# A change to a kernel

A Trainium2 kernel in Tile. Each change is traced through the code before it is run; then its result is given, and at the end why.

## The inputs

From the reference program:

~~~python
D_MODEL = 4096
BATCH = 1
SEQ = 256
DEPTH = 1
N_BRANCHES = 2
POOL_WIDTH = D_MODEL // 2
CONV_WIDTH = D_MODEL // 2
POOL_WINDOWS = (2, 4, 8, 16)
N_POOL_GROUPS = len(POOL_WINDOWS)
POOL_GROUP_DIM = POOL_WIDTH // N_POOL_GROUPS
CONV_K = 3
NORM_EPS = 1e-6
SPLIT_SIZES = (POOL_WIDTH, POOL_WIDTH, CONV_WIDTH, CONV_WIDTH, CONV_WIDTH, CONV_WIDTH,
               N_BRANCHES * D_MODEL)
PROJ_WIDTH = sum(SPLIT_SIZES)
SPLIT_POINTS = tuple(int(v) for v in np.cumsum(SPLIT_SIZES)[:-1])
kernel_name = "hybrid_pool_shortconv_gated_merge"
_drawn_inputs = setup_inputs
def setup_inputs(seed: int = 0) -> dict:
    key = jax.random.key(seed)
    ks = jax.random.split(key, 11)
    d = D_MODEL
    x = jax.random.normal(ks[0], (BATCH, SEQ, d), jnp.float32)
    norm_w = 1.0 + 0.02 * jax.random.normal(ks[1], (DEPTH, d), jnp.float32)
    w_in = jax.random.normal(ks[2], (DEPTH, d, PROJ_WIDTH), jnp.float32) * d ** -0.5
    pool_w = jax.random.normal(ks[3], (DEPTH, N_POOL_GROUPS, POOL_GROUP_DIM, POOL_GROUP_DIM), jnp.float32) * POOL_GROUP_DIM ** -0.5
    pool_scale = 1.0 + 0.1 * jax.random.normal(ks[4], (DEPTH, POOL_WIDTH), jnp.float32)
    conv_w = jax.random.normal(ks[5], (DEPTH, CONV_K, CONV_WIDTH), jnp.float32) * CONV_K ** -0.5
    conv_b = 0.02 * jax.random.normal(ks[6], (DEPTH, CONV_WIDTH), jnp.float32)
    gate_b = 0.02 * jax.random.normal(ks[7], (DEPTH, N_BRANCHES, d), jnp.float32)
    w_branch = jax.random.normal(ks[8], (DEPTH, N_BRANCHES, POOL_WIDTH, d), jnp.float32) * POOL_WIDTH ** -0.5
    w_out = jax.random.normal(ks[9], (DEPTH, d, d), jnp.float32) * d ** -0.5
    final_norm_w = 1.0 + 0.02 * jax.random.normal(ks[10], (d,), jnp.float32)
    return {"x": x, "norm_w": norm_w, "w_in": w_in, "pool_w": pool_w,
            "pool_scale": pool_scale, "conv_w": conv_w, "conv_b": conv_b,
            "gate_b": gate_b, "w_branch": w_branch, "w_out": w_out,
            "final_norm_w": final_norm_w}
def setup_inputs(seed=0):
    import zlib
    import numpy as np
    out = dict(_drawn_inputs(seed))
    spreads = {}
    factors = {'norm_w': 3.857, 'conv_b': 40.237, 'gate_b': 8.0, 'final_norm_w': 8.125, 'pool_scale': 8.0}
    for name, (base, spread) in spreads.items():
        noise = np.random.default_rng([zlib.crc32(name.encode()), seed]).standard_normal(out[name].shape)
        drawn = base * np.exp(spread * noise) if base else spread * noise
        out[name] = __import__('jax').numpy.asarray(drawn.astype(out[name].dtype))
    for name, factor in factors.items():
        out[name] = (out[name] * factor).astype(out[name].dtype)
    return out
~~~

## The kernel

This version passes the check below. Parts that the changes do not touch are left out, as marked.

~~~python
from collections import deque
from contextlib import ExitStack
import concourse.bass as bass
import concourse.tile as tile
from concourse import mybir
from concourse._compat import with_exitstack
from concourse.masks import make_identity
F32 = mybir.dt.float32
F32R = mybir.dt.float32r
BF16 = mybir.dt.bfloat16
AF = mybir.ActivationFunctionType
ALU = mybir.AluOpType
P = 128
T = 256
D = 4096
HALF = D // 2
NU = 1024
NH = 512
EPS = 1e-6
WINDOWS = (2, 4, 8, 16)
KB = 256
ND, NS, NB = 8, 6, 2
CELLS = 15
NRAW = 3
AHEAD = 4
TICK = 6
WARM = 18
TAIL = 3
SIX5 = "PPPPPSPSPSPSPSPS"
FIRST = (0, 1, 8, 2, 9, 3, 10, 11, 4, 12, 13, 5, 14, 6, 15, 7)
OPENED = 12
SIX4 = "PPPPSPSPSPSPSPSP"
SEVEN3 = "PPPSPSPSPSPSPSPS"
EIGHT3 = "PPPSSPSPSPSSPSPS"
EIGHT = "PSPSPSPSPSPSPSPS"
NINE = "PSPSPSPSSPSPSSPS"
HOST = "PPPBPPMMPSPSSPSSPSS"
OUT3 = "PSPSPSPSPSPSSPPP"
B0 = "PPPPSPSP"
B1 = "PSPSPSPP"
B1_LAST = "PSPPSPPP"
@with_exitstack
def hybrid_block(ctx: ExitStack, tc: tile.TileContext, x, xc, prm, rows_in, w_in, pool_w, w_branch, w_out, out):
    nc = tc.nc
    xf, of = x[0], out[0]
    gate_b, final_w = rows_in[0:2], rows_in[2]
    pin = tc.keep_in_program_order
    def act(dst, src, func=AF.Copy, **kw):
        return pin(nc.scalar.activation(dst, src, func, **kw))
    def tt(dst, a, b, op):
        return pin(nc.vector.tensor_tensor(out=dst, in0=a, in1=b, op=op))
    def mul(dst, a, b):
        return tt(dst, a, b, ALU.mult)
    def add(dst, a, b):
        return tt(dst, a, b, ALU.add)
    def sub(dst, a, b):
        return tt(dst, a, b, ALU.subtract)
    def stt(dst, a, s, b, op0, op1, **kw):
        return pin(nc.vector.scalar_tensor_tensor(out=dst, in0=a, scalar=s, in1=b, op0=op0, op1=op1, **kw))
    def load(dst, src):
        return pin(nc.sync.dma_start(dst, src))
    def feed(dst, src):
        return pin(nc.scalar.dma_start(dst, src))
    def move(dst, src):
        return pin(nc.gpsimd.dma_start(dst, src))
    def gather(dst, src):
        return pin(nc.gpsimd.dma_start(dst, src, accum_op=ALU.add))
    const = ctx.enter_context(tc.tile_pool(name="const", bufs=1))
    PSUM = bass.MemoryType.PSUM
    psum = ctx.enter_context(tc.tile_pool(name="psum", bufs=1, space=PSUM))
    dram = ctx.enter_context(tc.tile_pool(name="dram", bufs=1, space=bass.MemoryType.DRAM))
    def sb(name, shape, dt=F32):
        return const.tile(shape, dt, name=name)
    arena = sb("arena", [P, (4 * ND + 7 * NS + 8 * (NB - 1)) * KB], F32R)
    ring = sb("ring", [P, CELLS, 2, NH], F32R)
    raw = sb("raw", [P, NRAW, 2 * NU])
    E = sb("E", [P, 2, NU])
    Y = sb("Y", [P, 2, NU])
    sa = sb("sa", [P, 8, P])
    ident = sb("ident", [P, P])
    par = sb("par", [P, 112])
# ... lines 82 to 85 left out
    PE_ = [[psum.tile([P, NH], F32, name=f"sums{t}{n}") for n in range(2)] for t in range(2)]
    PF = [psum.tile([P, NH], F32, name=f"shared{i}") for i in range(4)]
    gates_d = dram.tile([2, 4, P, 2, NU], F32, name="gates_d")
    g_d = dram.tile([2, P, 2, NU], F32, name="g_d")
    y_d = dram.tile([2, 2, P, 4, 2, T], F32, name="y_d")
    m_d = dram.tile([4, P, 4, 2, T], F32, name="m_d")
    o_d = dram.tile([3, P, 2, NU], F32, name="o_d")
    xrows = xf.rearrange("(t p) d -> p t d", p=P)
    def norm_col(j):
        return par[:, j:j + 1]
    def tap_col(n, b):
        return par[:, 32 + 16 * n + b:33 + 16 * n + b]
    def bias_col(b):
        return par[:, 80 + b:81 + b]
    def scale_col(b):
        return par[:, 96 + b:97 + b]
    opening = ExitStack()
    ctx.enter_context(opening)
    op = opening.enter_context(tc.tile_pool(name="opening", bufs=1))
    extra = op.tile([P, NS, 2, P], F32R, name="extra")
    bands_open = ExitStack()
    ctx.enter_context(bands_open)
    band_pool = {}
    Q3, Q5, Q6, Q7, A12, A22, A11, A21 = range(8)
    LAST = ("s", NS + NB - 1)
    ninth = {}
    last_pair = {}
    def open_last(dt):
        stack = ExitStack()
        ctx.enter_context(stack)
        pool = stack.enter_context(tc.tile_pool(name="last", bufs=1, side="right"))
        last_pair.update(stack=stack, tile=pool.tile([P, 8 * KB], dt, name="last_pair"))
    open_last(F32R)
    def place(region):
        kind, i = region
        if kind == "p":
            return 4 * KB * i, 4
        if kind == "q":
            return (4 * ND + 14 + 4 * i) * KB, 4
        if i < NS:
            return (4 * ND + 7 * i) * KB, 7
        return (4 * ND + 7 * NS + 8 * (i - NS)) * KB, 8
    class Operand:
        def __init__(self, kind, region):
            self.o, room = place(region)
            n = 4 if kind == "P" else room
            self.kind, self.region, self.n = kind, region, n
            self.ready = False
        @property
        def view(self):
            n = self.n
            if self.region == LAST:
                q = last_pair["tile"][:, 0:n * KB]
            else:
                q = arena[:, self.o:self.o + n * KB]
            return q.rearrange("p (a o c) -> p a o c", a=2, o=n)
        def standing(self, k, t):
            i = (0 if self.kind == "P" else 4) + {(1, 0): 0, (1, 1): 1, (0, 0): 2, (0, 1): 3}[k, t]
            if i == self.n:
                e = extra[:, self.region[1]]
                return e[:, 0], e[:, 1]
            return self.view[:, 0, i], self.view[:, 1, i]
        def entry(self, i):
            if self.kind == "P":
                return (ninth["tile"][:, 0, i], ninth["tile"][:, 1, i]) if i < 4 else (
                    self.view[:, 0, i - 4], self.view[:, 1, i - 4])
            return self.view[:, 0, i], self.view[:, 1, i]
    class Ring:
        def __init__(self):
            self.head, self.live = 0, set()
        def alloc(self, n):
            cells = [(self.head + i) % CELLS for i in range(n)]
            if self.live & set(cells):
                return None
            self.live |= set(cells)
            self.head = (self.head + n) % CELLS
            return cells
        def release(self, cell):
            self.live.remove(cell)
    rg = Ring()
    def runs(cells):
        at = 0
        while at < len(cells):
            n = 1
            while at + n < len(cells) and cells[at + n] == cells[at] + n:
                n += 1
            yield slice(at, at + n), slice(cells[at], cells[at] + n)
            at += n
    def highs(cells, src):
        for i, c in runs(cells):
            act(ring[:, c, 0], src[:, i])
    def lows(cells, src):
        for i, c in runs(cells):
            sub(ring[:, c, 1], src[:, i], ring[:, c, 0].bitcast(F32))
    def high(cell, a=0, b=NH):
        return ring[:, cell, 0, a:b]
    def low(cell, a=0, b=NH):
        return ring[:, cell, 1, a:b]
    def quarters(tile_):
        return tile_.rearrange("p a (b c) -> p (a b) c", c=NH)
    class Step:
        def __init__(self, unit, kind, src=None, op=None, **kw):
            self.unit, self.kind, self.src, self.op = unit, kind, src, op
            self.__dict__.update(kw)
            self.raw = None
            self.prepared = False
            self.pre, self.mid = [], []
        def first(self):
            if self.kind == "B":
                return []
            def rounded(cells):
                self.q = self.raw.rearrange("p (i c) -> p i c", i=4)
                self.cells = cells
                if self in steps[:2]:
                    for i in range(4):
                        if self is steps[0] and i == 0:
                            copy(ring[:, cells[0], 0], self.q[:, 0])
                        else:
                            highs(cells[i:i + 1], self.q[:, i:i + 1])
                else:
                    highs(cells, self.q[:, 0:len(cells)])
            return [(3 if self.kind == "S" else 4, None, rounded)]
        def rest(self):
            if self.kind == "P":
                def rests(_):
                    if self in steps[:2]:
                        for i in range(4):
                            if self is steps[0] and i % 2 == 0:
                                x_low(0, 1 - i // 2)
                            lows(self.cells[i:i + 1], self.q[:, i:i + 1])
                    else:
                        lows(self.cells, self.q)
                return [(None, None, rests)] + self.mid
            if self.kind == "S":
                def added(_):
                    q = self.q
                    add(sums[:, 0:2], q[:, 3:4].to_broadcast([P, 2, NH]), q[:, 1:3])
                    add(sums[:, 2], sums[:, 0], q[:, 2])
                    add(sums[:, 3], sums[:, 2], q[:, 0])
                    lows(self.cells, q[:, 0:3])
                def split(cells):
                    self.sum_cells = cells
                    highs(cells[0:2], sums[:, 0:2])
                    highs(cells[2:4], sums[:, 2:4])
                    lows(cells, sums)
                return [(None, None, added)] + self.mid + [(4, None, split)]
            if self.kind == "B":
                def parts(cells):
                    self.cells = cells
                    highs(cells, quarters(E))
                    lows(cells, quarters(E))
                return [(4, lambda: self.unit.flags.get("base"), parts)]
            def pooled(cells):
                self.pool_cells = cells
                q = quarters(E)[:, 2 * self.g:2 * self.g + 2]
                highs(cells, q)
                lows(cells, q)
            return [(None, None, lambda _: lows(self.cells, self.q)),
                    (2, lambda: self.unit.flags.get(f"pooled{self.g}"), pooled)]
        def groups(self):
            gs = []
            if self is steps[0]:
                for k in (1, 0):
                    for n in (1, 0):
# ... lines 250 to 282 left out
    EB = [("E", t, n) for t in range(2) for n in range(2)]
    FB = [("F", t, n) for t in range(2) for n in range(2)]
    class Join:
        slot, prepared = None, False
    class Unit:
        def __init__(self, name, src, seq, ops, epi, scaled=False, before=None, dst=None):
            self.name, self.scaled, self.before, self.epi, self.dst = name, scaled, before, epi, dst or E
            self.flags = {}
            self.urgent, self.lead = None, 2
            self.pending = deque()
            self.join = Join()
            self.cornered = False
            self.steps = []
            for kind, i in seq:
                self.steps.append(Step(self, kind, src(i), ops[i], toks=(0, 1), halves=(0, 1), final=True,
                                       closing=False))
            self.rotates, self.late = True, False
            self.main = list(self.steps)
            self.main[-1].closing = self.main[-1].kind == "S"
            self.s = any(st.kind == "S" for st in self.steps)
            self.total, self.seen = {}, {}
            for st in self.main:
                if st.kind == "P":
                    for b in EB:
                        self.total[b] = self.total.get(b, 0) + 6
                else:
                    for b in FB + EB:
                        if b != ("E", 1, 0):
                            self.total[b] = self.total.get(b, 0) + 3
        def closed(self, banks):
            return all(self.seen.get(b, 0) == self.total.get(b, 0) for b in banks)
    def bank_of(b):
        kind, t, n = b
        return PF[2 * t + n] if kind == "F" else PE_[t][n]
    def shared(i):
        return PF[i]
    def evacuate(u, t, n):
        kw = dict(scale=rin[:, t:t + 1]) if u.scaled and not u.late else {}
        act(u.dst[:, t, n * NH:(n + 1) * NH], PE_[t][n], **kw)
    CORNER = {("F", 1, 1): 0, ("F", 0, 1): 1, ("F", 0, 0): 2, ("F", 1, 0): 3}
    def copy_corners(u):
        while u.pending and u.join.slot is not None:
            b = u.pending.popleft()
            act(u.join.slot[:, CORNER[b]], bank_of(b))
    def corner_sums(u):
        copy_corners(u)
        if u.cornered or u.pending or u.join.slot is None or not u.closed(FB):
            return
        u.cornered = True
        q = u.join.slot
        add(q[:, 0], q[:, 2], q[:, 0])
        add(q[:, 3], q[:, 0], q[:, 3])
        sub(q[:, 0:2], q[:, 1:2].to_broadcast([P, 2, NH]), q[:, 0::3])
    def combine(u):
        d = u.dst
        if u.s:
            corner_sums(u)
            assert u.cornered
            q = u.join.slot.rearrange("p (n t) c -> p t n c", n=2)
            d4 = d.rearrange("p t (n c) -> p t n c", n=2)
            if u.late:
                for t in range(2):
                    gather(d4[:, t], q[:, t])
            elif u.scaled:
                for t in range(2):
                    stt(d4[:, t], q[:, t], rin[:, t:t + 1], d4[:, t], ALU.mult, ALU.add)
            else:
                add(d4, d4, q)
            u.join.prepared = True
        u.flags["base"] = True
        quiet[0] = now[0] + QUIET
        if u.urgent:
            u.urgent()
    def corners(d):
        def q(t, n):
            return d[:, t, n * NH:(n + 1) * NH]
        act(q(0, 1), shared(0))
        add(q(1, 0), q(0, 1), shared(3))
        add(q(1, 1), q(1, 0), shared(2))
        sub(d[:, :, 0:NH], shared(1).rearrange("p (o n) -> p o n", o=1).to_broadcast([P, 2, NH]),
            d[:, 1].rearrange("p (n c) -> p n c", n=2))
    def transposes(src, done):
        items = []
        for j in range(4):
            def f(j=j):
                for i in range(2):
                    for t in range(2):
                        c = (2 * j + i) * P
                        pin(nc.tensor.transpose(shared(j)[:, i * T + t * P:i * T + (t + 1) * P],
                                                src[:, t, c:c + P], ident))
                done(j)
            items.append(f)
        return items
    def pairs(items):
        return [lambda a=a, b=b: (a(), b()) for a, b in zip(items[::2], items[1::2])]
    def put(dst, src):
        for k in range(2):
            move(dst[:, :, 1 - k], src.rearrange("p (q k) t -> p q k t", k=2)[:, :, k])
    def chan(tile_):
        return tile_.rearrange("p a n -> p (a n)").rearrange("p (b t) -> p b t", t=T)
    def bankview(j):
        return shared(j).rearrange("p (b t) -> p b t", t=T)
    def gap(n):
        return [None] * n
    units = []
    x_regions = [("p", i) for i in range(ND)] + [("s", i) for i in range(NS + NB)]
    def make_ops(kinds):
        return [Operand(k, r) for k, r in kinds]
    x_ops = make_ops([("P" if r[0] == "p" else "S", r) for r in x_regions])
    y_ops = [make_ops([("P", ("p", i)) for i in range(6)] + [("S", ("s", i)) for i in (0, 1)]),
             make_ops([("P", r) for r in (("p", 6), ("p", 7), ("q", 0), ("q", 1), ("q", 2))] +
                      [("S", ("s", i)) for i in (6, 4, 5)])]
    m_ops = make_ops([("P" if r[0] == "p" else "S", r) for r in x_regions])
    def sequence(text, np_, total, both):
        text = [c for c in text if c in "PS"]
        ns = text.count("S")
        assert len(text) == total
        ss = list(range(np_, np_ + ns))
        ps = list(range(np_)) + list(range(np_ + ns, total))
        assert total - np_ - ns <= both
        return [(c, (ss if c == "S" else ps).pop(0)) for c in text]
    def seq_x(text):
        if text is FIRST:
            return [("P", i) for i in FIRST]
        if text is NINE:
            ps, ss = list(range(ND - 1)), list(range(ND, ND + NS + NB)) + [ND - 1]
            return [(c, (ss if c == "S" else ps).pop(0)) for c in text]
        return sequence(text, ND, ND + NS + NB, NB)
    def seq_y(text):
        return sequence(text, 8 - text.count("S"), 8, 0)
    def in_unit(name, col, epi, text, **kw):
        units.append(Unit(name, lambda i: w_in[col // NU, i], seq_x(text), x_ops, epi, scaled=True, **kw))
        units[-1].text = text
        return units[-1]
    def silu_y(late):
        def silu(t):
            act(Y[:, t], Y[:, t], AF.Silu, **(dict(scale=rin[:, t:t + 1]) if late else {}))
        return gap(18 if late else 3) + [lambda: silu(0), None, lambda: silu(1)]
    def rescale(d):
        return gap(18) + [lambda: act(d[:, 0], d[:, 0], scale=rin[:, 0:1]), None,
                          lambda: act(d[:, 1], d[:, 1], scale=rin[:, 1:2])]
    def conv_units(c, first):
        base = 2 * HALF + c * NU
        def b_epi(u):
            def copy(j):
                act(chan(Y)[:, 2 * j:2 * j + 2], bankview(j))
            return gap(6) + transposes(E, copy) + [lambda: move(g_d[c], Y)]
        def c_epi(u):
            def copy(j):
                if j == 3:
                    for i in range(4):
                        act(chan(E)[:, 2 * i:2 * i + 2], bankview(i))
            def taps(j):
                v, y = chan(E)[:, 2 * j:2 * j + 2], chan(Y)
                for i in range(2):
                    b = 2 * j + i
                    kb = 8 * c + b
                    act(y[:, b], v[:, i], AF.Identity, scale=tap_col(2, kb), bias=bias_col(kb))
                for i in range(2):
                    b = 2 * j + i
                    kb = 8 * c + b
                    for s in (1, 2):
                        stt(y[:, b, s:], v[:, i, 0:T - s], tap_col(2 - s, kb), y[:, b, s:], ALU.mult, ALU.add)
            items = gap(6) + pairs(transposes(E, copy)) + gap(1)
            for j, n in enumerate((1, 7, 9, 9)):
                items += gap(n) + [lambda j=j: taps(j)]
            return items + [lambda: move(E, g_d[c])] + gap(6) + [lambda: mul(E, E, Y), lambda: put(y_d[1, c], chan(E))]
        in_unit(f"cz{c}", base + 3 * HALF, lambda u: silu_y(False), FIRST if first else SIX4, dst=Y)
        in_unit(f"cb{c}", base + HALF, b_epi, EIGHT).urgent = lambda: mul(E, E, Y)
        u = in_unit(f"cu{c}", base, lambda u: rescale(Y) + (band_items(0) if c == 0 else []), EIGHT3, dst=Y)
        u.late, u.rotates = True, False
        in_unit(f"cc{c}", base + 2 * HALF, c_epi, EIGHT).urgent = lambda: mul(E, E, Y)
    def pool_units(c):
        u = in_unit(f"pz{c}", HALF + c * NU, lambda u: silu_y(c == 1) + (gap(4) + band_items(1) if c else []),
                    HOST if c else SIX4, dst=Y)
        if c:
            u.late, u.rotates = True, False
        in_unit(f"pu{c}", c * NU, lambda u: [], EIGHT).urgent = lambda: None
    def band_items(c):
        if c == 0:
            pool = bands_open.enter_context(tc.tile_pool(name="bands", bufs=1))
            band_pool.update(cnt=pool.tile([P, 2], F32, name="cnt"),
                             bands=pool.tile([P, 2, T], F32R, name="bands"),
                             edge=pool.tile([P, 2, P], F32R, name="edge"),
                             ic=pool.tile([P, 16], F32, name="ic"))
            for t in range(16):
                pin(nc.gpsimd.memset(band_pool["ic"][:, t:t + 1], 1.0 / (t + 1)))
        cnt, bands, edge = (band_pool[k] for k in ("cnt", "bands", "edge"))
        def scratch(g):
            return sa[:, 4 + 2 * g:6 + 2 * g].rearrange("p o c -> p (o c)")
        def select(q, pattern, base, mult):
            pin(nc.gpsimd.affine_select(out=q, in_=q, pattern=pattern, base=base, channel_multiplier=mult,
                                        compare_op=ALU.is_ge, fill=0.0))
        def trailing():
            for g in range(2):
                w, q = WINDOWS[2 * c + g], scratch(g)[:, 0:P]
                pin(nc.gpsimd.memset(q, 1.0))
                select(q, [[-1, P]], 0, 1)
                select(q, [[1, P]], w - 1, -1)
        def counts():
            for g in range(2):
                pin(nc.vector.tensor_reduce(out=cnt[:, g:g + 1], in_=scratch(g)[:, 0:P], axis=mybir.AxisListType.X,
                                            op=ALU.add))
            pin(nc.vector.tensor_scalar(out=cnt, in0=cnt, scalar1=-1.0, scalar2=None, op0=ALU.mult))
        def leading():
            for g in range(2):
                w, q = WINDOWS[2 * c + g], scratch(g)
                pin(nc.gpsimd.memset(q, 1.0))
                select(q, [[1, T]], 0, -1)
                select(q, [[-1, T]], w - 1, 1)
        def finished():
            for g in range(2):
                w, q = WINDOWS[2 * c + g], scratch(g)
                stt(edge[:, g], ident, -float(w), q[:, 0:P], ALU.mult, ALU.add)
                stt(bands[:, g, 0:P], ident, cnt[:, g:g + 1], q[:, 0:P], ALU.mult, ALU.add)
                pin(nc.vector.tensor_copy(bands[:, g, P:T], q[:, P:T]))
        return [trailing] + gap(4) + [counts, leading] + gap(4) + [finished]
    def band_sums(st):
        c = st.band
        for b in range(8):
# ... lines 503 to 506 left out
            bands, edge = band_pool["bands"], band_pool["edge"]
            pin(nc.tensor.matmul(o, high(c0, *ab), bands[:, g], start=True, stop=False))
            pin(nc.tensor.matmul(o, low(c0, *ab), bands[:, g], start=False, stop=False))
            pin(nc.tensor.matmul(o[:, P:T], high(c1, *ab), edge[:, g], start=False, stop=False))
            pin(nc.tensor.matmul(o[:, P:T], low(c1, *ab), edge[:, g], start=False, stop=True))
        for q in st.cells:
            rg.release(q)
        e = chan(E)
        for i in range(2):
            w = WINDOWS[2 * c + i]
            for j in (2 * i, 2 * i + 1):
                act(e[:, 2 * j:2 * j + 2], bankview(j), scale=1.0 / w)
                mul(e[:, 2 * j:2 * j + 2, 0:w - 1], bankview(j)[:, :, 0:w - 1],
                    band_pool["ic"][:, None, 0:w - 1].to_broadcast([P, 2, w - 1]))
            st.unit.flags[f"pooled{i}"] = True
    def mix(st):
        g = st.g
        for t in range(2):
            o = shared(2 * g + t)
            for k in range(4):
                ab = (k % 2) * T + t * P, (k % 2) * T + (t + 1) * P
                ah, al = high(st.pool_cells[k // 2], *ab), low(st.pool_cells[k // 2], *ab)
                h, l = high(st.cells[k]), low(st.cells[k])
                for i, (a, b) in enumerate(((ah, h), (ah, l), (al, h))):
                    pin(nc.tensor.matmul(o, a, b, start=(k, i) == (0, 0), stop=(k, i) == (3, 2)))
        for q in st.cells + st.pool_cells:
            rg.release(q)
        cs = slice(g * NH, (g + 1) * NH)
        for t in range(2):
            mul(Y[:, t, cs], shared(2 * g + t), Y[:, t, cs])
        if g == 1:
            c = st.c
            def copy(j):
                for i in range(2):
                    b = 2 * j + i
                    act(chan(E)[:, b], bankview(j)[:, i], scale=scale_col(8 * c + b))
            queue.extend(gap(3) + transposes(Y, copy) + [lambda: put(y_d[0, c], chan(E))])
    def gate_unit(n, c):
        def epi(u):
            def bias(t):
                gather(E[:, t], gate_b[n, None, c * NU:(c + 1) * NU].to_broadcast([P, NU]))
            def ninth_in():
                move(sa[:, 4:].rearrange("p o c -> p (o c)"), xc[ND - 1])
            def ninth_scaled():
                for k in range(2):
                    v = sa[:, 6 - 2 * k:8 - 2 * k]
                    act(v, v, scale=norm_col(2 * (ND - 1) + k))
            def ninth_high():
                act(ninth["tile"][:, 0], sa[:, 0:4])
            def ninth_low():
                sub(ninth["tile"][:, 1], sa[:, 0:4], ninth["tile"][:, 0].bitcast(F32))
            pause = gap(12)
            if (n, c) == (0, 0):
                ninth_in()
                pause = [ninth_scaled, None, lambda: sums_s(sa)] + gap(3) + [ninth_high, None, ninth_low] + gap(3)
            return (rescale(E) if u.late else gap(1)) + [lambda: bias(0), lambda: bias(1)] + pause + [
                lambda: act(E[:, 0], E[:, 0], AF.Sigmoid), None,
                lambda: act(E[:, 1], E[:, 1], AF.Sigmoid), lambda: move(gates_d[n, c], E)] + (
                    [lambda: move(Y, gates_d[0, 0])] if (n, c) == (1, 3) else [])
        text = HOST if (n, c) == (0, 0) else SEVEN3 if (n, c) == (1, 3) else NINE
        u = in_unit(f"g{n}_{c}", 6 * HALF + n * D + c * NU, epi, text)
        u.rotates, u.late = False, (n, c) != (1, 3)
    def spare():
        return last_pair["tile"].rearrange("p (a n) -> p a n", a=2)
    def branch_unit(n, c):
        def epi(u):
            if n == 0:
                return gap(8) + [lambda: mul(Y, E, Y)]
            turned = spare() if c < 3 else Y
            def gated():
                mul(E, E, spare())
                if c == 3:
                    last_pair["stack"].close()
                    open_last(F32R)
                    last_pair["again"] = True
            def copy(j):
                act(chan(turned)[:, 2 * j:2 * j + 2], bankview(j))
            def stored():
                put(m_d[c], chan(turned))
                merged[c] = now[0] + STORED
            return [lambda: move(spare(), gates_d[1, c])] + gap(6) + [gated, lambda: add(E, E, Y), None,
                lambda: c < 3 and move(Y, gates_d[0, c + 1])] + gap(3) + pairs(transposes(E, copy)) + [stored]
        text = (B1_LAST if c == 3 else B1) if n else B0
        u = Unit(f"b{n}_{c}", lambda i: w_branch[n, c, i], seq_y(text), y_ops[n], epi)
        u.urgent, u.lead, u.rotates = (lambda: None), 3, False
        units.append(u)
    merged = {}
    def out_unit(c):
        cs = slice(c * NU, (c + 1) * NU)
        def start():
            move(Y[:, 0], final_w[None, cs].to_broadcast([P, NU]))
        def epi(u):
            def row(t):
                gather(E[:, t], xrows[:, t, cs])
            def square(t):
                act(Y[:, 1], E[:, t], AF.Square, accum_out=ossq[:, t, c:c + 1])
            return gap(1) + [lambda: row(0), lambda: row(1)] + gap(14) + [
                lambda: square(0), lambda: square(1),
                lambda: mul(E, E, Y[:, 0:1].to_broadcast([P, 2, NU])), lambda: move(o_d[c], E)]
        text = (SIX5, EIGHT, EIGHT, OUT3)[c]
        units.append(Unit(f"o{c}", lambda i: w_out[c, i], seq_x(text), m_ops, epi, before=start))
    def sums_s(st):
        sub(st[:, Q5], st[:, A21], st[:, A22])
        sub(st[:, Q6], st[:, Q5], st[:, A11])
        sub(st[:, Q7], st[:, A11], st[:, A21])
        add(st[:, Q3], st[:, A12], st[:, Q6])
    def copy(dst, src):
        return pin(nc.vector.tensor_copy(dst, src))
    def x_fill(o, st):
        sums_s(st)
        copy(o.view[:, 0], st[:, 0:o.n])
        sub(o.view[:, 1], st[:, 0:o.n], o.view[:, 0].bitcast(F32))
        o.ready = True
    class Fill:
        def __init__(self, o, src, free, ready):
            self.o, self.free, self.ready, self.src = o, free, ready, src
            self.at = self.st = None
            self.phase = self.due = 0
        def fetch(self, st):
            self.at, self.st = now[0], st
            move(st[:, 4:8].rearrange("p o c -> p (o c)"), self.src)
        def advance(self, force):
            o, q = self.o, self.st[:, 0:self.o.n] if self.o.kind == "S" else self.st[:, 4:8]
            if not force and (now[0] < self.due or (self.phase != 1 and now[0] < quiet[0])):
                return False
            if self.phase == 0 and o.kind == "S":
                sums_s(self.st)
                self.phase, self.due = 1, now[0] + 4
            elif self.phase < 2:
                act(o.view[:, 0], q)
                self.phase, self.due = 2, now[0] + 1
            else:
                sub(o.view[:, 1], q, o.view[:, 0].bitcast(F32))
                o.ready = True
                fills.remove(self)
            return True
    stages = [sa]
    fills = deque()
    now, quiet = [0], [0]
    LANDING, STORED, QUIET = 8, 7, 5
    def pop_fill(force=None):
        now[0] += 1
        for f in list(fills):
            if f.at is not None and f.free() and (now[0] >= f.at + LANDING or f.o is force):
                if f.advance(f.o is force):
                    break
        used = [f.st for f in fills if f.at is not None]
        nxt = next((f for f in fills if f.at is None), None)
        if nxt is None or not nxt.ready():
            return
        st = next((q for q in stages if not any(q is u for u in used)), None)
        if st is not None:
            nxt.fetch(st)
    conv_units(0, True)
    conv_units(1, False)
    for c in range(2):
        pool_units(c)
    for c_ in range(4):
        for n_ in range(2):
            gate_unit(n_, c_)
    last_x = units[-1]
# ... lines 668 to 672 left out
    def insert(u, c, owner):
        ms = [Step(owner, "M", pool_w[2 * c + g], g=g, c=c) for g in range(2)]
        main = list(u.main)
        u.steps = [Step(owner, "B", band=c) if k == "B" else ms.pop(0) if k == "M" else main.pop(0)
                   for k in u.text]
    names = {u.name: u for u in units}
    insert(names["pz1"], 0, names["pu0"])
# ... lines 680 to 684 left out
    for o in x_ops + y_ops[0] + y_ops[1] + m_ops:
        o.left = sum(1 for s in steps if s.op is o)
    def freed(o):
        if o.region == LAST:
            return lambda: "again" in last_pair
        return lambda: all(p.left == 0 for p in o.prev)
    warm = op.tile([P, 2 * P], BF16, name="warm")
# ... lines 692 to 694 left out
    for _ in range(WARM):
        pin(nc.tensor.matmul(shared(3)[:, 0:2 * P], warm[:, 0:P], warm, start=True, stop=True))
    def rstd_of(q, r, name):
        a = q.shape[1]
        m = sb(f"{name}_m", [P, a])
        s = sb(f"{name}_s", [P, a])
        pin(nc.vector.tensor_reduce(out=m, in_=q, axis=mybir.AxisListType.X, op=ALU.add))
        pin(nc.vector.tensor_scalar(out=m, in0=m, scalar1=1.0 / D, scalar2=EPS, op0=ALU.mult, op1=ALU.add))
        act(s, m, AF.Sqrt)
        pin(nc.vector.reciprocal(out=r, in_=s))
        mul(m, m, r)
        stt(m, m, -0.5, r, ALU.mult, ALU.mult)
        stt(r, m, 1.5, r, ALU.add, ALU.mult)
    def fetch_rows(c):
        (move if c else load)(E, xrows[:, :, c * NU:(c + 1) * NU])
    def square(c):
        q = E
        act(q[:, 0], q[:, 0], AF.Square, accum_out=ssq[:, 0, c:c + 1])
        stt(q[:, 1], q[:, 1], 1.0, q[:, 1], ALU.mult, ALU.mult, accum_out=ssq[:, 1, c:c + 1])
    first_order = FIRST
    xt = Y.rearrange("p a n -> p (a n)").rearrange("p (s o c) -> p s o c", s=4, c=P)
    def fetch_x(j):
        q, src = xt[:, j % 4].rearrange("p o c -> p (o c)"), xc[first_order[j]]
        if j:
            load(q, src)
        else:
            load(q[:, 0:2 * P], src[:, 0:2 * P])
            feed(q[:, 2 * P:], src[:, 2 * P:])
    staged = [j for j in range(16) if x_ops[first_order[j]].kind == "S"]
    def x_low(j, k):
        i, s = first_order[j], slice(2 - 2 * k, 4 - 2 * k)
        o = x_ops[i]
        stt(o.view[:, 1, s], xt[:, j % 4, s], norm_col(2 * i + k), o.view[:, 0, s].bitcast(F32),
            ALU.mult, ALU.subtract)
    def x_direct(j):
        i = first_order[j]
        o, q = x_ops[i], xt[:, j % 4]
        for k in (1, 0):
            s = slice(2 - 2 * k, 4 - 2 * k)
            act(o.view[:, 0, s], q[:, s], scale=norm_col(2 * i + k))
        if j:
            for k in (1, 0):
                x_low(j, k)
        o.ready = True
    def x_scale(j):
        i = first_order[j]
        q = xt[:, j % 4]
        for k in range(2):
            act(sa[:, 6 - 2 * k:8 - 2 * k], q[:, 2 - 2 * k:4 - 2 * k], scale=norm_col(2 * i + k))
    def x_sums(j):
        o = x_ops[first_order[j]]
        x_fill(o, sa)
        if o.n == 7:
            e = extra[:, o.region[1]]
            copy(e[:, 0], sa[:, A21])
            sub(e[:, 1], sa[:, A21], e[:, 0].bitcast(F32))
    def item(fn, *args):
        return (None, None, lambda _: fn(*args))
    def before(i, fn, *args):
        steps[i].pre.append(item(fn, *args))
# ... lines 755 to 762 left out
    def root():
        rstd_of(ssq, rin[:, 0:2], "rin")
        pin(nc.vector.tensor_scalar(out=rin[:, 2:3], in0=rin[:, 1:2], scalar1=-1.0, scalar2=None, op0=ALU.mult))
# ... lines 766 to 779 left out
    def lay(i, items):
        work.extend((i, size, guard, fn) for size, guard, fn in items)
    def done(i):
        steps[i].prepared = True
# ... lines 784 to 800 left out
    def pump():
        while True:
            moved = False
            nl = state["nl"]
            if nl < len(loaded) and (nl < NRAW or loaded[nl - NRAW].prepared):
                issue_load(loaded[nl])
                state["nl"] += 1
                moved = True
            if work and work[0][0] <= state["limit"]:
                i, size, guard, fn = work[0]
                ready = steps[i].src is None or steps[i].raw is not None
                if ready and (guard is None or guard()):
                    block = rg.alloc(size) if size else True
                    if block is not None:
                        work.popleft()
                        fn(block)
                        moved = True
            if not moved:
                return
    def flush():
        while queue:
            f = queue.popleft()
            if f:
                f()
    def tick():
        if queue:
            f = queue.popleft()
            if f:
                f()
        pop_fill()
    def multiply(u, st, group):
        b, mm, release = group
        ps = bank_of(b)
        for lhs, rhs in mm:
            n = u.seen.get(b, 0)
            pin(nc.tensor.matmul(ps, lhs, rhs, start=n == 0, stop=n == u.total[b] - 1))
            u.seen[b] = n + 1
        for part in release:
            rg.release(part)
        state["mm"] += len(mm)
    def after_group(u, b, st):
        if u is not last:
            if b in u.total and u.closed([b]) and b not in u.flags:
                u.flags[b] = True
                if b[0] == "E":
                    evacuate(u, b[1], b[2])
                else:
                    u.pending.append(b)
        if u.s and u is not last:
            corner_sums(u)
        while state["mm"] >= TICK:
            state["mm"] -= TICK
            tick()
        state["limit"] = state["now"] + min(AHEAD, state["now"] + 1)
        if u.urgent and st is u.steps[-1]:
            state["limit"] = state["now"] + u.lead
        pump()
    fetch_x(0)
    act(ssq[:, 0, 0:1], ident[:, 0:1])
    pump()
    def room(o):
        return range(o.o, o.o + (4 if o.region[0] in "pq" else 7 if o.region[1] < NS else 8) * KB, KB)
    holders = {c: o for o in x_ops for c in room(o)}
    for ops in (y_ops[0], y_ops[1], m_ops):
        for o in ops:
            o.prev = [holders[c] for c in room(o) if c in holders]
        for o in ops:
            holders.update((c, o) for c in room(o))
    def queue_fills():
        for n in range(2):
            for i in [s.op for s in names[f"b{n}_0"].main]:
                j = y_ops[n].index(i)
                fills.append(Fill(i, y_d[n, j // 4][:, j % 4].rearrange("p k t -> p (k t)"), freed(i),
                                  lambda: True))
        for o in [s.op for s in names["o0"].main]:
            j = m_ops.index(o)
            c = j // 4
            fills.append(Fill(o, m_d[c][:, j % 4].rearrange("p k t -> p (k t)"), freed(o),
                              lambda c=c: c in merged and now[0] >= merged[c]))
    def run_step(u, st):
        if st.kind in "BM":
            (band_sums if st.kind == "B" else mix)(st)
            state["mm"] += 10 if st.kind == "B" else 24
            after_group(u, None, st)
            return
        while not st.op.ready:
            pop_fill(st.op)
        gs = st.groups()
        for i, g in enumerate(gs):
            multiply(u, st, g)
            if i == len(gs) - 1:
                st.op.left -= 1
            after_group(u, g[0], st)
    for u in units:
        if u.name == "b0_0":
            last_pair["stack"].close()
            open_last(F32)
        if not u.rotates:
            u.join.slot = quarters(Y if u.name[0] == "g" else spare() if u.name[0] == "b" else E)
        if u is names["g1_0"]:
            bands_open.close()
            ninth["stack"] = ExitStack()
            ctx.enter_context(ninth["stack"])
            pool = ninth["stack"].enter_context(tc.tile_pool(name="ninth", bufs=1))
            ninth["tile"] = pool.tile([P, 2, 4, P], F32R, name="ninth")
        if u is last_x:
            ninth["stack"].close()
            more = ctx.enter_context(tc.tile_pool(name="more", bufs=1))
            stages.append(more.tile([P, 8, P], F32, name="sb"))
            queue_fills()
        if u is last:
            break
        for st in u.steps:
            assert st.prepared, (u.name, st.kind)
            run_step(u, st)
            state["now"] += 1
            if state["now"] == OPENED:
                opening.close()
                sums = ctx.enter_context(tc.tile_pool(name="parts", bufs=1)).tile([P, 4, NH], F32, name="parts")
            pump()
            if u.before and st is u.steps[len(u.steps) * 3 // 4]:
                flush()
                u.before()
        flush()
        combine(u)
        queue.extend(u.epi(u))
        pump()
    parked = {}
    def unpark(c):
        i = len(loaded) + c
        parked[c] = raw[:, i % NRAW].rearrange("p (t n) -> p t n", t=2)
        load(parked[c], o_d[c])
    lead = last.steps[:-TAIL]
    combined = False
    for st in lead:
        assert st.prepared, (last.name, st.kind)
        run_step(last, st)
        state["now"] += 1
        pump()
        if st is lead[len(lead) // 2]:
            flush()
            last.before()
        if not combined and last.closed(FB):
            combined = True
            flush()
            rest = sums.rearrange("p (t a) n -> p t (a n)", t=2)
            move(rest, xrows[:, :, 3 * NU:])
            corners(E)
            root_ = sb("root", [P, 1])
            queue.extend([None] * 4 + [lambda: add(E, E, rest), lambda: act(root_, rin[:, 0:1], AF.Sqrt)])
    flush()
    for c in range(3):
        unpark(c)
    def finish_half(t, n):
        cs = slice(n * NH, (n + 1) * NH)
        add(E[:, t, cs], PE_[t][n], E[:, t, cs])
        act(sa[:, 4 * n:4 * n + 4].rearrange("p o c -> p (o c)"), E[:, t, cs], AF.Square,
            accum_out=ossq[:, t, 3 + n:4 + n])
        mul(rest[:, t, cs], E[:, t, cs], Y[:, 0, cs])
    def finish(t):
        r = rout[:, t:t + 1]
        rstd_of(ossq[:, t:t + 1], r, f"rout{t}")
        for c in range(4):
            v = rest[:, t] if c == 3 else parked[c][:, t]
            if c == 1:
                act(v, v, scale=r)
            else:
                pin(nc.vector.tensor_scalar(out=v, in0=v, scalar1=r, scalar2=None, op0=ALU.mult))
# ... lines 969 to 983 left out
def kernel(**inputs):
# ... lines 985 to 989 left out
    def pairs_of(w):
        k, n = w.shape
        return w.reshape(k // 256, 2, 128, n // 1024, 2, 512)[:, ::-1, :, :, ::-1].transpose(3, 0, 2, 1, 4, 5).reshape(
            n // 1024, k // 256, 128, 2048)
    def channels(a):
        return a.reshape(-1, 128).T
# ... lines 996 to 1009 left out
    for name, a in data.items():
        a = _np.ascontiguousarray(a)
        arrays[f"in_{name}_dram"] = a
        args.append(nc.dram_tensor(f"in_{name}_dram", a.shape, _mybir.dt.from_np(a.dtype), kind="ExternalInput").ap())
    args.append(nc.dram_tensor("out_0_dram", (1, 256, 4096), _mybir.dt.float32, kind="ExternalOutput").ap())
# ... lines 1015 to 1019 left out
~~~

## The check

Each version is built for the chip and then run in the instruction-level simulator with its race detector on. The run must end, and the outputs must be finite and agree with the reference within bounds. A version can fail by a data race, a semaphore race, a deadlock, NaN or inf, wrong values, a read of memory that it has not written, or a refusal by the build. The simulator fills memory that was never written with NaN and refuses most reads of bytes that still belong to an earlier tile. Tile gives a tile its slot at its first write; tiles of one tag take their slots in the order in which the code first writes them, while other ready work may be reordered; a deadlock over slots is found when the kernel is built.

## Change 1, to the kernel above

~~~diff
--- before.py
+++ after.py
@@ -31,9 +31,11 @@
 OPENED = 12
 SIX4 = "PPPPSPSPSPSPSPSP"
 SEVEN3 = "PPPSPSPSPSPSPSPS"
-EIGHT3 = "PPPSSPSPSPSSPSPS"
+EIGHT3 = "PPPSPSPSSPSPSSPS"
 EIGHT = "PSPSPSPSPSPSPSPS"
 NINE = "PSPSPSPSSPSPSSPS"
+NINE_A = "PSPSSPSPSSPSPSPS"
+NINE_B = "PSPSPSPSSPSSPSPS"
 HOST = "PPPBPPMMPSPSSPSSPSS"
 OUT3 = "PSPSPSPSPSPSSPPP"
 B0 = "PPPPSPSP"
@@ -108,7 +110,7 @@
     band_pool = {}
     Q3, Q5, Q6, Q7, A12, A22, A11, A21 = range(8)
     LAST = ("s", NS + NB - 1)
-    ninth = {}
+    side = {}
     last_pair = {}
     def open_last(dt):
         stack = ExitStack()
@@ -147,8 +149,8 @@
             return self.view[:, 0, i], self.view[:, 1, i]
         def entry(self, i):
             if self.kind == "P":
-                return (ninth["tile"][:, 0, i], ninth["tile"][:, 1, i]) if i < 4 else (
-                    self.view[:, 0, i - 4], self.view[:, 1, i - 4])
+                s = side["tile"]
+                return (s[:, 0, i], s[:, 1, i]) if i < 4 else (self.view[:, 0, i - 4], self.view[:, 1, i - 4])
             return self.view[:, 0, i], self.view[:, 1, i]
     class Ring:
         def __init__(self):
@@ -220,14 +222,17 @@
                 def added(_):
                     q = self.q
                     add(sums[:, 0:2], q[:, 3:4].to_broadcast([P, 2, NH]), q[:, 1:3])
+                    lows(self.cells[2:3], q[:, 2:3])
                     add(sums[:, 2], sums[:, 0], q[:, 2])
+                    lows(self.cells[0:2], q[:, 0:2])
                     add(sums[:, 3], sums[:, 2], q[:, 0])
-                    lows(self.cells, q[:, 0:3])
                 def split(cells):
                     self.sum_cells = cells
                     highs(cells[0:2], sums[:, 0:2])
-                    highs(cells[2:4], sums[:, 2:4])
-                    lows(cells, sums)
+                    for i in (2, 3):
+                        highs(cells[i:i + 1], sums[:, i:i + 1])
+                    lows(cells[0:2], sums[:, 0:2])
+                    lows(cells[2:4], sums[:, 2:4])
                 return [(None, None, added)] + self.mid + [(4, None, split)]
             if self.kind == "B":
                 def parts(cells):
@@ -350,6 +355,7 @@
                 add(d4, d4, q)
             u.join.prepared = True
         u.flags["base"] = True
+        hush[0] = now[0] + (HUSH if u.late else 0)
         quiet[0] = now[0] + QUIET
         if u.urgent:
             u.urgent()
@@ -404,7 +410,7 @@
     def seq_x(text):
         if text is FIRST:
             return [("P", i) for i in FIRST]
-        if text is NINE:
+        if text.count("S") > NS + NB:
             ps, ss = list(range(ND - 1)), list(range(ND, ND + NS + NB)) + [ND - 1]
             return [(c, (ss if c == "S" else ps).pop(0)) for c in text]
         return sequence(text, ND, ND + NS + NB, NB)
@@ -414,6 +420,15 @@
         units.append(Unit(name, lambda i: w_in[col // NU, i], seq_x(text), x_ops, epi, scaled=True, **kw))
         units[-1].text = text
         return units[-1]
+    def side_items():
+        i, q = ND - 1, side["tile"]
+        def scaled():
+            for k in range(2):
+                v = sa[:, 6 - 2 * k:8 - 2 * k]
+                act(v, v, scale=norm_col(2 * i + k))
+        move(sa[:, 4:].rearrange("p o c -> p (o c)"), xc[i])
+        return [scaled, None, lambda: sums_s(sa)] + gap(3) + [
+            lambda: act(q[:, 0], sa[:, 0:4]), None, lambda: sub(q[:, 1], sa[:, 0:4], q[:, 0].bitcast(F32))]
     def silu_y(late):
         def silu(t):
             act(Y[:, t], Y[:, t], AF.Silu, **(dict(scale=rin[:, t:t + 1]) if late else {}))
@@ -438,28 +453,29 @@
                     b = 2 * j + i
                     kb = 8 * c + b
                     act(y[:, b], v[:, i], AF.Identity, scale=tap_col(2, kb), bias=bias_col(kb))
-                for i in range(2):
-                    b = 2 * j + i
-                    kb = 8 * c + b
-                    for s in (1, 2):
+                for s in (1, 2):
+                    for i in range(2):
+                        b = 2 * j + i
+                        kb = 8 * c + b
                         stt(y[:, b, s:], v[:, i, 0:T - s], tap_col(2 - s, kb), y[:, b, s:], ALU.mult, ALU.add)
             items = gap(6) + pairs(transposes(E, copy)) + gap(1)
-            for j, n in enumerate((1, 7, 9, 9)):
+            for j, n in enumerate((1, 7, 8, 8)):
                 items += gap(n) + [lambda j=j: taps(j)]
             return items + [lambda: move(E, g_d[c])] + gap(6) + [lambda: mul(E, E, Y), lambda: put(y_d[1, c], chan(E))]
-        in_unit(f"cz{c}", base + 3 * HALF, lambda u: silu_y(False), FIRST if first else SIX4, dst=Y)
-        in_unit(f"cb{c}", base + HALF, b_epi, EIGHT).urgent = lambda: mul(E, E, Y)
-        u = in_unit(f"cu{c}", base, lambda u: rescale(Y) + (band_items(0) if c == 0 else []), EIGHT3, dst=Y)
+        u = in_unit(f"cz{c}", base + 3 * HALF, lambda u: silu_y(u.late) + (gap(4) + side_items() if first else []),
+                    FIRST if first else SIX4, dst=Y)
+        u.rotates, u.late = first, not first
+        in_unit(f"cb{c}", base + HALF, b_epi, NINE_B if c else NINE_A).urgent = lambda: mul(E, E, Y)
+        u = in_unit(f"cu{c}", base, lambda u: rescale(Y), EIGHT3, dst=Y)
         u.late, u.rotates = True, False
-        in_unit(f"cc{c}", base + 2 * HALF, c_epi, EIGHT).urgent = lambda: mul(E, E, Y)
+        in_unit(f"cc{c}", base + 2 * HALF, c_epi, NINE_A).urgent = lambda: mul(E, E, Y)
     def pool_units(c):
-        u = in_unit(f"pz{c}", HALF + c * NU, lambda u: silu_y(c == 1) + (gap(4) + band_items(1) if c else []),
-                    HOST if c else SIX4, dst=Y)
-        if c:
-            u.late, u.rotates = True, False
+        u = in_unit(f"pz{c}", HALF + c * NU, lambda u: silu_y(True) + gap(4) + band_items(c), HOST if c else SIX4, dst=Y)
+        u.late, u.rotates = True, False
         in_unit(f"pu{c}", c * NU, lambda u: [], EIGHT).urgent = lambda: None
     def band_items(c):
         if c == 0:
+            side["stack"].close()
             pool = bands_open.enter_context(tc.tile_pool(name="bands", bufs=1))
             band_pool.update(cnt=pool.tile([P, 2], F32, name="cnt"),
                              bands=pool.tile([P, 2, T], F32R, name="bands"),
@@ -545,20 +561,7 @@
         def epi(u):
             def bias(t):
                 gather(E[:, t], gate_b[n, None, c * NU:(c + 1) * NU].to_broadcast([P, NU]))
-            def ninth_in():
-                move(sa[:, 4:].rearrange("p o c -> p (o c)"), xc[ND - 1])
-            def ninth_scaled():
-                for k in range(2):
-                    v = sa[:, 6 - 2 * k:8 - 2 * k]
-                    act(v, v, scale=norm_col(2 * (ND - 1) + k))
-            def ninth_high():
-                act(ninth["tile"][:, 0], sa[:, 0:4])
-            def ninth_low():
-                sub(ninth["tile"][:, 1], sa[:, 0:4], ninth["tile"][:, 0].bitcast(F32))
-            pause = gap(12)
-            if (n, c) == (0, 0):
-                ninth_in()
-                pause = [ninth_scaled, None, lambda: sums_s(sa)] + gap(3) + [ninth_high, None, ninth_low] + gap(3)
+            pause = side_items() + gap(3) if (n, c) == (0, 0) else gap(12)
             return (rescale(E) if u.late else gap(1)) + [lambda: bias(0), lambda: bias(1)] + pause + [
                 lambda: act(E[:, 0], E[:, 0], AF.Sigmoid), None,
                 lambda: act(E[:, 1], E[:, 1], AF.Sigmoid), lambda: move(gates_d[n, c], E)] + (
@@ -642,8 +645,8 @@
             return True
     stages = [sa]
     fills = deque()
-    now, quiet = [0], [0]
-    LANDING, STORED, QUIET = 8, 7, 5
+    now, quiet, hush = [0], [0], [0]
+    LANDING, STORED, QUIET, HUSH = 8, 7, 5, 14
     def pop_fill(force=None):
         now[0] += 1
         for f in list(fills):
@@ -652,7 +655,7 @@
                     break
         used = [f.st for f in fills if f.at is not None]
         nxt = next((f for f in fills if f.at is None), None)
-        if nxt is None or not nxt.ready():
+        if nxt is None or not nxt.ready() or now[0] < hush[0]:
             return
         st = next((q for q in stages if not any(q is u for u in used)), None)
         if st is not None:
@@ -891,6 +894,11 @@
             if i == len(gs) - 1:
                 st.op.left -= 1
             after_group(u, g[0], st)
+    def open_side():
+        stack = ExitStack()
+        ctx.enter_context(stack)
+        pool = stack.enter_context(tc.tile_pool(name="side", bufs=1))
+        side.update(stack=stack, tile=pool.tile([P, 2, 4, P], F32R, name="side"))
     for u in units:
         if u.name == "b0_0":
             last_pair["stack"].close()
@@ -899,12 +907,9 @@
             u.join.slot = quarters(Y if u.name[0] == "g" else spare() if u.name[0] == "b" else E)
         if u is names["g1_0"]:
             bands_open.close()
-            ninth["stack"] = ExitStack()
-            ctx.enter_context(ninth["stack"])
-            pool = ninth["stack"].enter_context(tc.tile_pool(name="ninth", bufs=1))
-            ninth["tile"] = pool.tile([P, 2, 4, P], F32R, name="ninth")
+            open_side()
         if u is last_x:
-            ninth["stack"].close()
+            side["stack"].close()
             more = ctx.enter_context(tc.tile_pool(name="more", bufs=1))
             stages.append(more.tile([P, 8, P], F32, name="sb"))
             queue_fills()
@@ -917,6 +922,7 @@
             if state["now"] == OPENED:
                 opening.close()
                 sums = ctx.enter_context(tc.tile_pool(name="parts", bufs=1)).tile([P, 4, NH], F32, name="parts")
+                open_side()
             pump()
             if u.before and st is u.steps[len(u.steps) * 3 // 4]:
                 flush()
~~~

### Trace

1. Hunks in diff order.
   - Constants: `EIGHT3` is reordered; `NINE_A` and `NINE_B` are new step texts.
   - `ninth` becomes `side`, a dictionary that holds a stack and a tile; `entry` reads `side["tile"]`.
   - `added` and `split`: the `lows`/`highs` of ring cells and `sums` are issued in smaller pieces.
   - `combine`: sets `hush[0]`, a fill delay.
   - `seq_x`: the nine-S rule goes by count.
   - `side_items`: new helper; stages `xc[7]` in `sa`, scales, sums, writes the side tile.
   - `c_epi`: tap order and gaps change. `cz1` becomes late, without rotation; `cb`, `cc` use nine S steps; `cu0` loses the band items.
   - `pool_units`: both `pz` are late; band items run for both; `band_items(0)` closes the side stack and opens `bands`.
   - `gate_unit`: `g0_0` uses `side_items()` in place of the `ninth_*` closures.
   - `pop_fill`: the hush test. Main loop: `open_side` at step 12 and at `g1_0`; closed at `last_x`.

2. Step texts. `NINE_A` splits as PS PSS PS PSS PS PS PS, 16 letters with nine S. `NINE_B` is PS PS PS PSS PSS PS PS, 16 with nine S. New `EIGHT3` is PPP S PS PSS PS PSS PS, 16 with eight S, so `sequence` gets np=8, ns=8 and no remainder. `text.count("S") > NS + NB` is 9 > 8 for the three nine-S texts and false for `EIGHT` and `HOST` (seven S). The lists give seven P operands, then eight S operands plus operand 7 last. This closes.

3. Split writes. In `added`, `lows(self.cells[2:3], q[:, 2:3])` and `lows(self.cells[0:2], q[:, 0:2])` cover cells 0 to 2, as before. In `split`, cells 0 to 3 each get a high before their low on a tracked tile. The source `sums` is complete before `split` runs, since `added` precedes it in the list. Closed.

4. Taps. With s outermost, block b still gets its Identity, then s=1, then s=2, each reading and writing `y[:, b, s:]`. The order per block is unchanged, and Tile tracks the dependency.

5. Does `cz1` clash in its new late form? Its join slot is E, while `cc0`'s queue still uses E. That queue has about 45 items. A unit has 16 steps of some 20 products, and a tick comes every six, so about 50 ticks pass before the last S step (step 15) closes the F banks. Any remaining overlap is a tracked access to one tile. `combine` flushes the queue, and then `gather(d4[:, t], q[:, t])` moves E into Y, both SBUF operands on the gpsimd queue, which the Trainium skill's DMA page names as the only queue for accumulate. The rescale by `rin` is in `silu_y(True)`. No fault shows.

6. Space. Per partition: arena 82·256·4 = 83968; ring 61440; raw 24576; E and Y 16384; sa 4096; ident 512; par 448; together 191424. `last_pair` adds 8192, giving 199616. Before step 12, `extra` (6144) and `warm` (512) give 206272. After it, `parts` (8192) and `side` (4096) give 211904. The Trainium skill's SBUF page gives about 208 KiB, 212992. The earlier `ninth` stood beside `parts` with the same 211904, so `side` fits. What remains is about 1,000 bytes less small tiles. `bands` needs 8 + 2048 + 1024 + 64 = 3144 before padding, so it cannot stand beside `side`; it must take bytes of the closed `side`.

7. First life of the side tile. `open_side()` runs at `state["now"] == OPENED`, in `cz0`. At the end of `cz0`, `queue.extend(u.epi(u))` calls `side_items()`, which binds `q = side["tile"]`, the tile just opened. About 19 ticks later it is filled. `cb0` reads it only at its last S step. `cc0`, `cb1` and `cc1` read it too. `pz0` has text `SIX4` and does not. At the end of `pz0`, `band_items(0)` runs `side["stack"].close()`, after the last read of this life. Closed for `cz0` to `pz0`.

8. Second life: which tile does `g0_0` write? The unit order is `g0_0`, then `g1_0`. At the end of `g0_0`, `queue.extend(u.epi(u))` evaluates `pause = side_items() + gap(3)` at once. Its first line, `i, q = ND - 1, side["tile"]`, binds then. The dictionary still holds the tile opened in `cz0`, closed at `pz0`. Only in the next trip does `if u is names["g1_0"]:` run `bands_open.close()` and `open_side()`, which stores a new tile. The removed closures read `ninth["tile"]` inside their bodies, run during `g1_0`, so they found the new tile. The new lambdas hold the old one: `act(q[:, 0], sa[:, 0:4])` and the `sub` into `q[:, 1]` write the first tile.

9. Consequence for the readers. `g1_0` has text `NINE`; its ninth S step uses operand 7, and `entry` returns `s = side["tile"]`, the new tile. No printed line writes that tile: `side_items` is called only for `cz0` and `g0_0`, both bound to the old one. The matmuls of `g1_0` and of the later `NINE` gates read a tile without a writer. This is certain on every schedule.

10. Consequence for the old tile. Tile's release of a tile depends on all its accessors. The old side tile's accessors now include the ScalarE write and VectorE `sub` traced in `g1_0`. Step 6 shows that `bands` must have its bytes, so the first writes of the bands pool (the `ic` memsets, then on VectorE `counts`' writes of `cnt` and `finished`'s of `edge` and `bands`) wait for that release.
    Those writes are pinned and come before the late `sub` on VectorE. On ScalarE, the late `act` is pinned behind `act(e[:, 2 * j:2 * j + 2], bankview(j), scale=1.0 / w)` of `band_sums`, which follows matmuls that read `bands`.
    So `bands` waits for the late writes, and the late writes wait for work that needs `bands`: a cycle over a slot. (`band_sums` is partly left out, but these lines are printed.)

11. Remaining places. The hush test only delays fetches; `fills` is empty until `last_x`, and no `late` combine after it sets a hush without limit. A forced `pop_fill(st.op)` raises `now[0]` on each call, so the loop passes the 14 ticks.

12. Weighing. One cause, the early binding of `q` in `side_items` for `g0_0`, has two effects. The new side tile is read without ever being written (step 9), and the old tile's release is held past the pool that must reuse its bytes (step 10). The second lies earlier in program order, at `pz0`, and is met while the build assigns slots, before any simulated read. A report of the unwritten tile is the nearest alternative, if the builder meets that read first or ends the old tile's life at the close. The forecast is a deadlock over slots at build.

Verdict before the run: it deadlocks (chance of passing: 3 in 100).

### Result

The version deadlocked.

~~~text
DeadlockException: Deadlock detected!
  line 1021, in kernel: with _tile.TileContext(nc) as tc:
~~~

## Trying a fix

Steps 8 and 10 found this: `side_items` binds `q = side["tile"]` when `g0_0` queues its epilogue, before `open_side()` at `g1_0`. The late writes hold the first side tile's bytes against `bands`. The `DeadlockException` names only line 1021, the context's line in `kernel`.

~~~diff
--- before.py
+++ after.py
@@ -422,5 +422,5 @@
         return units[-1]
     def side_items():
-        i, q = ND - 1, side["tile"]
+        i = ND - 1
         def scaled():
             for k in range(2):
@@ -429,5 +429,6 @@
         move(sa[:, 4:].rearrange("p o c -> p (o c)"), xc[i])
         return [scaled, None, lambda: sums_s(sa)] + gap(3) + [
-            lambda: act(q[:, 0], sa[:, 0:4]), None, lambda: sub(q[:, 1], sa[:, 0:4], q[:, 0].bitcast(F32))]
+            lambda: act(side["tile"][:, 0], sa[:, 0:4]), None,
+            lambda: sub(side["tile"][:, 1], sa[:, 0:4], side["tile"][:, 0].bitcast(F32))]
     def silu_y(late):
         def silu(t):
~~~

The lookup now happens when the items run: in `cb0` for the first tile, in `g1_0` for the second. Both are filled well before their ninth S step, and the first has no access after `pz0` closes it. Space stays at 211904 bytes plus small tiles. The remaining risk is a second fault in ring occupancy or in the left-out rotation code, hidden by the failed build; the printed counts show none. Chance of passing: 88 in 100.

The patched version passed the check.

The pass confirms that reading `side["tile"]` inside the items removes the stop and that the second tile now has its writer; it does not prove which tile took the old bytes, and the patched version was not run on a chip. The patch cures the fault for the check, adds no order and gives up no part of the change. The printed code shows no other place to mend: `entry` already looks the tile up when it is called.

## Why change 1 failed

The deciding rule is that a tile's release depends on all its accessors, those traced after its pool has closed included. It comes from Tile's description; the binding comes from the code. Before the change the `ninth_*` closures looked up `ninth["tile"]` when they ran, after the new tile had been stored, so no closed tile gained a writer. That `bands` took the old bytes is likely, from the space count, and is not shown by the message.

On a chip. The build stops while the instructions are being ordered, so no program exists and nothing reaches a chip.

The trace in hindsight. The forecast was right. Step 8 decided it, with step 10 turning the stale binding into the slot cycle; the pass of the patched version bears out the binding.

Step 5 is false in "`combine` flushes the queue": `combine` holds no flush, and the unit loop calls `flush()` just before `combine(u)`. Its conclusion stands.

Step 6 leaned on `ninth` beside `parts` and left small tiles out of the total. Step 10 leaned on the partly omitted `band_sums`, and said so. The unwritten second tile of step 9 is absent from the patched version. The result settles the order left open in step 12: the build stopped first.

To carry over. When closures that looked up a dictionary entry at run time are merged into a helper that binds it at call time, check whether the entry is replaced between the call and the run, and whether the pool of the bound tile is already closed by then. A late write to a closed tile holds its release and can make a slot cycle.
